# Differential-attention score loop reworked to issue heads in pairs, with two score slots per PSUM bank and reordered transposes, value products and square sums

A Trainium2 kernel in raw Bass, reviewed for correctness before it was run.

## The reference

~~~python
import math
import jax
import jax.numpy as jnp
from jax import lax
import numpy as np
D_MODEL = 1024
BATCH = 1
SEQ = 256
DEPTH = 2
DEC_BATCH = 1
DEC_SEQ = 64
PAST_LEN = 128
CHUNK = 64
Q_BLOCK = 128
EPS = 1e-6
ROPE_THETA = 10000.0
H_A = 4
DK_A = 48
DV_A = 96
GATE_RANK = 16
GATE_TAU = 16.0
W_B = 256
CONV_W = 3
H_C = 4
D_C = 48
DV_C = 2 * D_C
MIX_WIDTH = H_A * DV_A + W_B + H_C * DV_C
IN_SIZES = (H_A * DK_A, H_A * DK_A, H_A * DV_A, GATE_RANK, H_A * DV_A,
            W_B, W_B, W_B, H_C * 2 * D_C, H_C * 2 * D_C, H_C * DV_C)
N_IN = sum(IN_SIZES)
D_FF = 2816
N_EXPERTS = 8
TOP_K = 2
D_FF_E = 3584
N_DENSE = (DEPTH + 1) // 2
N_MOE = DEPTH // 2
kernel_name = 'hymba_gla_conv_diffattn_streaming_step'
F32 = jnp.float32
def rmsnorm(x, g):
    x32 = x.astype(F32)
    y = x32 * lax.rsqrt(jnp.mean(x32 * x32, axis=-1, keepdims=True) + EPS)
    return (y * g.astype(F32)).astype(x.dtype)
def rope(x, pos):
    half = x.shape[-1] // 2
    inv_freq = ROPE_THETA ** (-jnp.arange(half, dtype=F32) / half)
    ang = pos.astype(F32)[:, None] * inv_freq[None, :]
    cos = jnp.cos(ang)[None, :, None, None, :]
    sin = jnp.sin(ang)[None, :, None, None, :]
    x32 = x.astype(F32)
    x1, x2 = x32[..., :half], x32[..., half:]
    return jnp.concatenate([x1 * cos - x2 * sin, x2 * cos + x1 * sin], axis=-1).astype(x.dtype)
def split_cols(proj):
    outs, off = [], 0
    for n in IN_SIZES:
        outs.append(proj[..., off:off + n])
        off += n
    return outs
def gla_chunk(s0, q, k, v, lg):
    q32, k32, v32 = q.astype(F32), k.astype(F32), v.astype(F32)
    b = jnp.cumsum(lg.astype(F32), axis=1)
    L = q.shape[1]
    causal = jnp.tril(jnp.ones((L, L), dtype=bool))
    diff = b[:, :, None] - b[:, None, :]
    decay = jnp.exp(jnp.where(causal[None, :, :, None, None], diff, -jnp.inf))
    att = jnp.einsum('bthd,bshd,btshd->bhts', q32, k32, decay)
    o = jnp.einsum('bhts,bshe->bthe', att, v32) + jnp.einsum('bthd,bhde->bthe', q32 * jnp.exp(b), s0)
    b_last = b[:, -1]
    k_dec = k32 * jnp.exp(b_last[:, None] - b)
    s1 = jnp.exp(b_last)[..., None] * s0 + jnp.einsum('bshd,bshe->bhde', k_dec, v32)
    return s1, o
def gla_recurrence(s0, q, k, v, lg):
    B, L = q.shape[:2]
    if L <= CHUNK:
        s1, o = gla_chunk(s0, q, k, v, lg)
        return o, s1
    n = L // CHUNK
    def to_chunks(a):
        return jnp.moveaxis(a.reshape((B, n, CHUNK) + a.shape[2:]), 1, 0)
    def step(s, xs):
        return gla_chunk(s, *xs)
    s_last, o = lax.scan(step, s0, (to_chunks(q), to_chunks(k), to_chunks(v), to_chunks(lg)))
    o = jnp.moveaxis(o, 0, 1).reshape(B, L, H_A, DV_A)
    return o, s_last
def short_conv(bg, cg, hg, w_conv, buf):
    u = cg * hg
    up = jnp.concatenate([buf, u], axis=1)
    L = u.shape[1]
    y = w_conv[0] * up[:, 0:L]
    for j in range(1, CONV_W):
        y = y + w_conv[j] * up[:, j:j + L]
    return bg * y, up[:, -(CONV_W - 1):]
def diff_core(q, k, v, lam, mask):
    s = jnp.einsum('bqhcd,bkhcd->bhcqk', q, k, preferred_element_type=F32) * (D_C ** -0.5)
    if mask is not None:
        s = jnp.where(mask, s, -jnp.inf)
    p = jax.nn.softmax(s, axis=-1)
    a = p[:, :, 0] - lam * p[:, :, 1]
    return jnp.einsum('bhqk,bkhe->bqhe', a, v.astype(F32))
def diff_prompt(q, k, v, lam):
    B, S = q.shape[:2]
    nb = S // Q_BLOCK
    qb = jnp.swapaxes(q.reshape(B, nb, Q_BLOCK, H_C, 2, D_C), 0, 1)
    k_chunk = jnp.arange(S) // CHUNK
    def block(args):
        qi, i = args
        q_chunk = (i * Q_BLOCK + jnp.arange(Q_BLOCK)) // CHUNK
        mask = k_chunk[None, :] <= q_chunk[:, None]
        return diff_core(qi, k, v, lam, mask)
    o = lax.map(block, (qb, jnp.arange(nb)))
    return jnp.swapaxes(o, 0, 1).reshape(B, S, H_C, DV_C)
def swiglu(x, wg, wu, wd):
    return (jax.nn.silu(x @ wg) * (x @ wu)) @ wd
def moe_ffn(x, w_r, wg, wu, wd):
    B, L, D = x.shape
    xt = x.reshape(-1, D)
    logits = jnp.dot(xt, w_r, preferred_element_type=F32)
    top_v, top_i = lax.top_k(logits, TOP_K)
    w = jax.nn.softmax(top_v, axis=-1)
    gates = jnp.einsum('tk,tke->te', w, jax.nn.one_hot(top_i, N_EXPERTS, dtype=F32))
    y = jnp.zeros(xt.shape, F32)
    for e in range(N_EXPERTS):
        h = jax.nn.silu(xt @ wg[e]) * (xt @ wu[e])
        y = y + gates[:, e:e + 1] * jnp.dot(h, wd[e], preferred_element_type=F32)
    return y.astype(x.dtype).reshape(B, L, D)
def hybrid_layer(x, pos, gla_s0, conv_buf, k_past, v_past, lam_init,
                 g_mix, w_in, w_g2, b_g2, g_gla, w_conv, g_q, g_k,
                 lq1, lk1, lq2, lk2, g_sub, w_out, g_ffn, ffn):
    Bsz, L, _ = x.shape
    dt = x.dtype
    xn = rmsnorm(x, g_mix)
    qa, ka, va, ga, ra, bb, cb, hb, qc, kc, vc = split_cols(xn @ w_in)
    q = qa.reshape(Bsz, L, H_A, DK_A) * (DK_A ** -0.5)
    k = ka.reshape(Bsz, L, H_A, DK_A)
    v = va.reshape(Bsz, L, H_A, DV_A)
    lg = (jax.nn.log_sigmoid((ga @ w_g2 + b_g2).astype(F32)) / GATE_TAU).reshape(Bsz, L, H_A, DK_A)
    s0 = jnp.zeros((Bsz, H_A, DK_A, DV_A), F32) if gla_s0 is None else gla_s0.astype(F32)
    o_a, s1 = gla_recurrence(s0, q, k, v, lg)
    y_a = rmsnorm(o_a.astype(dt), g_gla).reshape(Bsz, L, H_A * DV_A) * jax.nn.silu(ra)
    buf0 = jnp.zeros((Bsz, CONV_W - 1, W_B), dt) if conv_buf is None else conv_buf
    y_b, buf1 = short_conv(bb, cb, hb, w_conv, buf0)
    lam = (jnp.exp(jnp.sum(lq1.astype(F32) * lk1.astype(F32)))
           - jnp.exp(jnp.sum(lq2.astype(F32) * lk2.astype(F32))) + lam_init)
    qd = rope(rmsnorm(qc.reshape(Bsz, L, H_C, 2, D_C), g_q), pos)
    kd = rope(rmsnorm(kc.reshape(Bsz, L, H_C, 2, D_C), g_k), pos)
    vd = vc.reshape(Bsz, L, H_C, DV_C)
    if k_past is None:
        o_c = diff_prompt(qd, kd, vd, lam)
    else:
        o_c = diff_core(qd, jnp.concatenate([k_past, kd], axis=1),
                        jnp.concatenate([v_past, vd], axis=1), lam, None)
    y_c = (rmsnorm(o_c.astype(dt), g_sub) * (1.0 - lam_init)).reshape(Bsz, L, H_C * DV_C)
    x = x + jnp.concatenate([y_a, y_b, y_c], axis=-1) @ w_out
    x = x + ffn(rmsnorm(x, g_ffn))
    return x, kd, vd, s1.astype(dt), buf1
def setup_inputs(seed: int = 0) -> dict:
    key = jax.random.key(seed)
    it = iter(list(jax.random.split(key, 32)))
    def nrm(shape, scale):
        return jax.random.normal(next(it), shape, F32) * scale
    def gain(shape):
        return 1.0 + 0.02 * jax.random.normal(next(it), shape, F32)
    return {
        'x_prompt': nrm((BATCH, SEQ, D_MODEL), 1.0),
        'x_sample': nrm((DEC_BATCH, DEC_SEQ, D_MODEL), 1.0),
        'state_gla': nrm((DEPTH, DEC_BATCH, H_A, DK_A, DV_A), 0.5),
        'state_conv': nrm((DEPTH, DEC_BATCH, CONV_W - 1, W_B), 1.0),
        'cache_k': nrm((DEPTH, DEC_BATCH, PAST_LEN, H_C, 2, D_C), 1.0),
        'cache_v': nrm((DEPTH, DEC_BATCH, PAST_LEN, H_C, DV_C), 1.0),
        'g_mix': gain((DEPTH, D_MODEL)),
        'w_in': nrm((DEPTH, D_MODEL, N_IN), D_MODEL ** -0.5),
        'w_g2': nrm((DEPTH, GATE_RANK, H_A * DK_A), GATE_RANK ** -0.5),
        'b_g2': nrm((DEPTH, H_A * DK_A), 0.1),
        'g_gla': gain((DEPTH, DV_A)),
        'w_conv': nrm((DEPTH, CONV_W, W_B), CONV_W ** -0.5),
        'g_q': gain((DEPTH, D_C)),
        'g_k': gain((DEPTH, D_C)),
        'lambda_q1': nrm((DEPTH, D_C), 0.1),
        'lambda_k1': nrm((DEPTH, D_C), 0.1),
        'lambda_q2': nrm((DEPTH, D_C), 0.1),
        'lambda_k2': nrm((DEPTH, D_C), 0.1),
        'g_sub': gain((DEPTH, DV_C)),
        'w_out': nrm((DEPTH, MIX_WIDTH, D_MODEL), MIX_WIDTH ** -0.5),
        'g_ffn': gain((DEPTH, D_MODEL)),
        'ffn_w_gate': nrm((N_DENSE, D_MODEL, D_FF), D_MODEL ** -0.5),
        'ffn_w_up': nrm((N_DENSE, D_MODEL, D_FF), D_MODEL ** -0.5),
        'ffn_w_down': nrm((N_DENSE, D_FF, D_MODEL), D_FF ** -0.5),
        'w_router': nrm((N_MOE, D_MODEL, N_EXPERTS), D_MODEL ** -0.5),
        'moe_w_gate': nrm((N_MOE, N_EXPERTS, D_MODEL, D_FF_E), D_MODEL ** -0.5),
        'moe_w_up': nrm((N_MOE, N_EXPERTS, D_MODEL, D_FF_E), D_MODEL ** -0.5),
        'moe_w_down': nrm((N_MOE, N_EXPERTS, D_FF_E, D_MODEL), D_FF_E ** -0.5),
    }
def reference(x_prompt, x_sample, state_gla, state_conv, cache_k, cache_v,
              g_mix, w_in, w_g2, b_g2, g_gla, w_conv, g_q, g_k,
              lambda_q1, lambda_k1, lambda_q2, lambda_k2, g_sub, w_out, g_ffn,
              ffn_w_gate, ffn_w_up, ffn_w_down, w_router, moe_w_gate, moe_w_up, moe_w_down):
    pos_p = jnp.arange(x_prompt.shape[1])
    pos_s = cache_k.shape[2] + jnp.arange(x_sample.shape[1])
    hp, hs = x_prompt, x_sample
    kp, vp, sp, cp = [], [], [], []
    ks, vs, ss, cs = [], [], [], []
    for l in range(DEPTH):
        lam_init = 0.8 - 0.6 * math.exp(-0.3 * l)
        i = l // 2
        if l % 2 == 0:
            def ffn(z, i=i):
                return swiglu(z, ffn_w_gate[i], ffn_w_up[i], ffn_w_down[i])
        else:
            def ffn(z, i=i):
                return moe_ffn(z, w_router[i], moe_w_gate[i], moe_w_up[i], moe_w_down[i])
        shared = (g_mix[l], w_in[l], w_g2[l], b_g2[l], g_gla[l], w_conv[l], g_q[l], g_k[l],
                  lambda_q1[l], lambda_k1[l], lambda_q2[l], lambda_k2[l], g_sub[l], w_out[l], g_ffn[l], ffn)
        hp, k_, v_, s_, c_ = hybrid_layer(hp, pos_p, None, None, None, None, lam_init, *shared)
        kp.append(k_); vp.append(v_); sp.append(s_); cp.append(c_)
        hs, k_, v_, s_, c_ = hybrid_layer(hs, pos_s, state_gla[l], state_conv[l],
                                          cache_k[l], cache_v[l], lam_init, *shared)
        ks.append(k_); vs.append(v_); ss.append(s_); cs.append(c_)
    return (hp, hs, jnp.stack(kp), jnp.stack(vp), jnp.stack(sp), jnp.stack(cp),
            jnp.stack(ks), jnp.stack(vs), jnp.stack(ss), jnp.stack(cs))
_drawn_inputs = setup_inputs
def setup_inputs(seed=0):
    import zlib
    import numpy as np
    out = dict(_drawn_inputs(seed))
    spreads = {}
    factors = {'g_gla': 8.863, 'g_sub': 4.133, 'g_ffn': 3.105}
    for name, (base, spread) in spreads.items():
        noise = np.random.default_rng([zlib.crc32(name.encode()), seed]).standard_normal(out[name].shape)
        drawn = base * np.exp(spread * noise) if base else spread * noise
        out[name] = jnp.asarray(drawn.astype(out[name].dtype))
    for name, factor in factors.items():
        out[name] = (out[name] * factor).astype(out[name].dtype)
    return out
~~~

## The kernel before

This version passed the check below.

Parts that the change does not touch are left out, as marked.

~~~python
from contextlib import ExitStack
from itertools import zip_longest
import numpy as np
import concourse.bass as bass
from concourse import mybir
F32 = mybir.dt.float32
FR = mybir.dt.float32r
BF = mybir.dt.bfloat16
I32 = mybir.dt.int32
U32 = mybir.dt.uint32
ALU = mybir.AluOpType
ACT = mybir.ActivationFunctionType
AX_X = mybir.AxisListType.X
P = 128
D = 1024
KB = D // P
SEQ, DEC, PAST = 256, 64, 128
T = SEQ + DEC
TILES = [(0, 128), (128, 128), (256, 64)]
NT = len(TILES)
CH = 64
CHUNKS = [(0, 0), (0, 64), (1, 0), (1, 64), (2, 0)]
H = 4
DK = 48
DV = 96
HW = 64
GR = 16
DEPTH = 2
EPS = 1e-6
FF = 2816
FB = FF // P
NE = 8
FE = 3584
FC = FE // 512
FEB = FE // P
MAXB = 3
LAM0 = [0.8 - 0.6 * float(np.exp(-0.3 * l)) for l in range(DEPTH)]
SC = DK ** -0.5
QA, KA, VA, GA, RA = 0, 192, 384, 768, 784
BB, CB, HB = 1168, 1424, 1680
QC, KC, VC = 1936, 2320, 2704
CONST = {}
# ... lines 43 to 47 left out
CONST_W = _at
CUT = KB * P
CR = 3
RING = 3
SLOT = 2 * CUT
HALF = FB // 2
UNITS = []
CUTS = []
# ... lines 56 to 83 left out
QN = {c[2:]: q for q, c in enumerate(CUTS)}
LAST_CUT = {c[0]: q for q, c in enumerate(CUTS)}
N_IN = 25
NWO = KB // 2
# ... lines 88 to 91 left out
WO_RING = "SSTDCCTO"
DN_RING = "SSODCCTT"
XT_RING = "CTCTSSOD"
def is_last_row_cut(c):
    return (c[2] == "wo" and c[5] == NWO - 1) or (c[2] == "d" and c[4] == HALF - 1)
ROW_CUTS = [q for q, c in enumerate(CUTS) if c[2] in ("wo", "d") and not is_last_row_cut(c)]
PIECE = 2048
UE = 3 * FC
NP = 2 * UE
PR = 7
SR = 3
assert 2 * NP % PR == 0 and 2 * NP % SR == 0 and PR * PIECE >= RING * SLOT
STRAIGHT = NE // 2 - 1
PSLOT = [6] + [(len(UNITS) + j) % RING for j in range(RING)] + [3, 4, 5]
AWAY = 100000.0
WIDE = FC // 2
GROUPS = [(8 * _g, 4, (2 * _g, 2 * _g + 1)) for _g in range(WIDE)] + [(8 * WIDE, 2, (FC - 1,))]
HT_AT = [_a + 2 * _n + 5 + _i for _a, _n, _ms in GROUPS[:-1] for _i in range(2)] + [4 * FC + 7]
SILU_AT = {_a + _n - 1 + SR: (_a + _n, _ms) for _a, _n, _ms in GROUPS}
GATED_AT = {_a + 2 * _n - 1 + SR: (_a + 2 * _n, _ms) for _a, _n, _ms in GROUPS}
# ... lines 112 to 115 left out
X_AT = NP - 3
HEADS = NT * H
FILL = [("vc", 2), ("va", 0), ("va", 1), ("va", 2), ("bb", 0), ("bb", 1), ("cb", 0), ("cb", 1), ("hb", 0), ("hb", 1), ("ra", 0), ("ra", 1)]
Q_FILL = 12
JOBS = {r: [] for r in "CTSOD"}
JOBS["T"] += [("par",)]
for _k in range(KB):
    JOBS[XT_RING[_k]].append(("xt", _k))
JOBS["T"] += [("bcast", 0), ("bcast", 1)]
for _l in range(DEPTH):
    JOBS["C"] += [c[2:] for c in CUTS[KC0[_l]:KC0[_l] + N_IN]]
    JOBS["C"] += [("yc", _l, t) for t in range(NT)]
    JOBS["T"] += [("tok", "kc", _l, 0), ("tok", "kc", _l, 1)] + [("par2",)] * (_l == 0) + [("tok", "kc", _l, 2)]
    JOBS["T"] += [("tok", "qc", _l, c) for c in range(3)]
    JOBS["T"] += [("pk", _l), ("kt", _l, 0), ("kt", _l, 1), ("kt", _l, 2), ("qt", _l, 0), ("tok", "vc", _l, 0)]
    for _n in range(HEADS + 2):
        if _n == HEADS:
            JOBS["T"].append(("hist", _l))
        if _n >= 2:
            JOBS["T"].append(("at", _l, _n - 2))
        if _n in (0, 1):
            JOBS["T"] += [("tok", "vc", _l, _n + 1), ("qt", _l, _n + 1)]
        if _n in (2, 3, 4):
            JOBS["T"] += [("kd", _l, _n - 2), ("tok", "va", _l, _n - 2)]
    JOBS["T"].append(("ya", _l, 2))
    JOBS["S"] += [("s", _l, n) for n in range(HEADS)] + [("ya", _l, 0), ("ya", _l, 1)]
    JOBS["O"] += [("oc", _l, t) for t in range(NT)]
    JOBS["D"] += [("ss", 2 * _l)] * _l + [("R", 2 * _l), ("gl", _l, 0), ("gl", _l, 1), ("att", _l, 0), ("att", _l, 1)]
    JOBS["D"] += [("U", _l, 0), ("U", _l, 1), ("oa", _l, 2), ("oa", _l, 0), ("oa", _l, 1), ("U", _l, 2)]
    for _o in range(KB):
        JOBS[WO_RING[_o]].append(("wo", _l, _o))
    if _l == 0:
        JOBS["D"] += [("ss", 1), ("R", 1)]
        for _f in range(FB):
            JOBS["C"].append(("g", _f))
            JOBS["T"].append(("u", _f))
        for _o in range(KB):
            JOBS[DN_RING[_o]].append(("dT", _o))
JOBS["S"] += [("xk", t, 0) for t in range(NT)]
JOBS["C"] += [("xk", t, 1) for t in range(NT)]
JOBS["D"] += [("lg",), ("lgr",), ("own",)]
JOBS["T"] += [("rk",), ("cnt",)]
class PsumRing:
    def __init__(self, banks, jobs, full, free):
        self.banks, self.full, self.free = banks, full, free
        self.n = {j: i for i, j in enumerate(jobs)}
        assert len(self.n) == len(jobs)
        self.count = len(jobs)
    def bank(self, job):
        return self.banks[self.n[job] % len(self.banks)]
# ... lines 166 to 184 left out
def build(nc, A, O):
    (y_p, y_s, k_p, v_p, gla_p, conv_p, k_s, v_s, gla_s, conv_s) = O
    hx = nc.dram_tensor("token_rows", (T, D), F32, kind="Internal").ap()
    table = nc.dram_tensor("slot_table", (P * MAXB * NE, 4), F32, kind="Internal").ap()
    with ExitStack() as ctx:
        def sb(name, shape, dt=F32, stack=ctx):
            return stack.enter_context(nc.sbuf_tensor(name, shape, dt))
        def sem(name):
            return ctx.enter_context(nc.semaphore(name))
        banks = [ctx.enter_context(nc.psum_tensor(f"bank{i}", [P, 512], F32)) for i in range(4)]
        score_banks = ctx.enter_context(nc.psum_tensor("bank45", [P, 2, 512], F32))
        banks += [score_banks[:, 0], score_banks[:, 1]]
        banks += [ctx.enter_context(nc.psum_tensor(f"bank{i}", [P, 512], F32)) for i in (6, 7)]
        scores_of = score_banks[:, :, 0:256]
        RC = PsumRing(banks[0:2], JOBS["C"], sem("C_full"), sem("C_free"))
        RT = PsumRing(banks[2:4], JOBS["T"], sem("T_full"), sem("T_free"))
        RS = PsumRing(banks[4:6], JOBS["S"], sem("S_full"), sem("S_free"))
        RO = PsumRing(banks[6:7], JOBS["O"], sem("O_full"), sem("O_free"))
        RD = PsumRing(banks[7:8], JOBS["D"], sem("D_full"), sem("D_free"))
        RING_OF = {"C": RC, "T": RT, "S": RS, "O": RO, "D": RD}
        layers = ExitStack()
        xT_lo = sb("xT_lo", [P, KB, T], FR, layers)
        Rb = sb("Rb", [P, T], F32, layers)
        layers.close()
        x = sb("x", [P, NT, D])
        before = ExitStack()
# ... lines 211 to 213 left out
        CG = sb("CG", [P, DEPTH, 2, NT, DK], F32, before)
        SG = sb("SG", [P, DEPTH, 2, NT, DK], F32, before)
# ... lines 216 to 267 left out
        S = sb("S", [P, len(CHUNKS) + 1, 2, DV], F32, front)
# ... lines 269 to 338 left out
        M = sb("M", [P, NT, NE])
# ... lines 340 to 412 left out
        NS = 12
# ... lines 414 to 420 left out
        def wait_cut_used(eng, q):
# ... lines 422 to 429 left out
            else:
                R = RT if c[2] == "u" else RC
# ... lines 432 to 454 left out
        HALVES = [slice(0, 512), slice(512, 1024)]
# ... lines 456 to 461 left out
        def _(sp):
# ... lines 463 to 502 left out
            wd_v = A["moe_w_down"][0].rearrange("e (c p b) n -> e c p b n", b=4, p=P)
            def pair(e, first, begin=False):
                for i in range(2 * NP):
                    h, q = divmod(i, NP)
# ... lines 507 to 516 left out
                    else:
                        sp.wait_ge(lo_ready, first + (i + 1))
                    if j < 2 * FC:
                        up, s, ms = gate_up(q)
# ... lines 521 to 542 left out
        def _(pool):
# ... lines 544 to 549 left out
            def rsqrt_scores(slot, rows, t):
                v, r, e = small_ss[0:rows, slot, 0:H], small_rs[0:rows, slot, 0:H], sm0e[0:rows]
                pool.wait_ge(RS.free, RS.emptied(("s", l, H * t + H - 1)))
                step(nc.gpsimd.tensor_tensor(e, sm0[0:rows, t], sm0[0:rows, t], ALU.mult))
                step(nc.gpsimd.tensor_scalar(e, e, EPS * DV, None, ALU.mult))
                pool.wait_ge(ss_ready, ss_count(l, "oc", t))
                step(nc.gpsimd.tensor_tensor(v, v, e, ALU.add))
                nc.gpsimd.tensor_tensor(r, v, half_neg[0:rows, 0:H], ALU.pow).then_inc(rs_ready, 1)
# ... lines 558 to 623 left out
            def history_out(l):
                pool.wait_ge(RT.free, RT.emptied(("hist", l)))
                for i, dst in enumerate((conv_p, conv_s)):
                    pool.dma_start(dst[l, 0].rearrange("j (b p) -> (j b) p", b=2), hrow[4 * i:4 * i + 4, :]).then_inc(cv_out, 16)
# ... lines 628 to 632 left out
            for l in range(DEPTH):
# ... lines 634 to 645 left out
                for what, t in heads_order:
# ... lines 647 to 655 left out
                    else:
                        rsqrt_scores(slot, rows, t)
                        if t < 2:
                            pool.wait_ge(RO.free, RO.emptied(("oc", l, t)))
                            scaled(slot, rows, H, Yc[0:rows, t], y_normed)
                states_out(l)
# ... lines 662 to 672 left out
            for t, (t0, rows) in enumerate(TILES):
                pool.wait_ge(RC.free, RC.emptied(("xk", t, 1)))
                pool.wait_ge(RS.free, RS.emptied(("xk", t, 0)))
                pool.dma_start(hx[t0:t0 + rows, :], x[0:rows, t, :]).then_inc(hx_out, 16)
            pool.dma_start(y_p[0].rearrange("(t p) d -> p t d", p=P), x[:, 0:2, :]).then_inc(rows_out, 16)
# ... lines 678 to 687 left out
            def gather():
                pool.indirect_dma_start(out=xg[:], out_offset=None, in_=hx[:, :], in_offset=bass.IndirectOffsetOnAxis(ap=idc[:, 0:1], axis=0),
                                        bounds_check=T - 1, oob_is_err=False).then_inc(xg_in, 16)
            def turn(n, first):
                pool.wait_ge(t_full, n * 9 + 2)
                if not first:
# ... lines 694 to 720 left out
        def _(act):
# ... lines 722 to 729 left out
            for name in ("g_q", "g_k", "lambda_q1", "lambda_k1", "lambda_q2", "lambda_k2"):
                n = DEPTH * A[name].shape[1]
                act.dma_start(brow[0:1, at:at + n], A[name].rearrange("l d -> (l d)").unsqueeze(0)).then_inc(brow_in, 16)
                at += n
            def hi(q):
# ... lines 735 to 791 left out
            for l in range(DEPTH):
# ... lines 793 to 815 left out
                def squares_oa(t):
# ... lines 817 to 822 left out
                    nc.scalar.copy(Ya[0:rows, t], b).then_inc(RD.free, 1)
                def squares_oc(t):
                    rows = TILES[t][1]
                    act.wait_ge(RO.full, RO.filled(("oc", l, t)))
                    squares(RO.bank(("oc", l, t))[0:rows, 0:384], rows)
                    nc.scalar.copy(Yc[0:rows, t], RO.bank(("oc", l, t))[0:rows, 0:384]).then_inc(RO.free, 1)
                def swish(b):
                    act.wait_ge(RC.free, RC.emptied(("ra", l, b)))
                    nc.scalar.activation(sraT[:, b], sraT[:, b], ACT.Silu).then_inc(sra_ready, 1)
                def probs(n):
                    t, h = divmod(n, H)
                    rows, keys = TILES[t][1], [128, 256, 192][t]
                    act.wait_ge(nm_ready, HEADS * l + n + 1)
                    if n >= 2:
                        act.wait_ge(am_ready, HEADS * l + n - 1)
                    s = scores_of
                    for c in range(2):
                        last = nc.scalar.activation(pe_[0:rows, n % 2, c, 0:keys], s[0:rows, c, 0:keys], ACT.Exp, bias=nm[0:rows, n % 2, c:c + 1],
                                                    accum_out=sm1[0:rows, n % 2:n % 2 + 1] if c else sm0[0:rows, t, h:h + 1])
                    last.then_inc(RS.free, 1)
                def probs_T(m):
                    t = m // H
                    rows = TILES[t][1]
                    act.wait_ge(RT.full, RT.filled(("at", l, m)))
                    b = RT.bank(("at", l, m)).rearrange("p (k n) -> p k n", k=4)
                    if t < 2:
                        nc.scalar.copy(aT[:, m % 2, 0:t + 1, :], b[:, 0:t + 1, :]).then_inc(RT.free, 1)
                    else:
# ... lines 851 to 886 left out
                hi(q0 + 13)
                heads_copy("kt", 2, kT)
                heads_copy("qt", 0, qT)
                hi(q0 + 14)
                if l:
                    act.wait_ge(v_out, 16 * 2)
                rows_copy("vc", 0, vc)
                for n in range(HEADS):
                    if n in (9, 10):
                        squares_oa(n - 9)
                    if n == 8:
                        squares_oa(2)
                    if n >= 2:
                        probs_T(n - 2)
                    if n in (6, 10):
                        squares_oc((n - 6) // 4)
                    probs(n)
                    if n == 0:
                        act.wait_ge(d_ready, 2 * l + 1)
                        decay_exp(ed, ed, 1.0 / 16)
                    if n in (0, 1):
                        rows_copy("vc", n + 1, vc)
                        heads_copy("qt", n + 1, qT)
                    if n in (2, 3, 4):
                        t = n - 2
                        rows = TILES[t][1]
                        copy_t(("kd", l, t), kdn[0:rows, t], RT.bank(("kd", l, t)).rearrange("p (r n) -> p r n", r=2)[0:rows, :, 0:P])
                        rows_copy("va", t, va)
# ... lines 915 to 929 left out
                swish(0)
                act.wait_ge(RT.full, RT.filled(("hist", l)))
                nc.scalar.copy(hrow, RT.bank(("hist", l))[0:8, 0:P]).then_inc(RT.free, 1)
                probs_T(HEADS - 2)
                hi(w0 + 1)
                swish(1)
# ... lines 936 to 1015 left out
            def row_squares(t):
# ... lines 1017 to 1020 left out
                nc.scalar.activation(hs[0:rows].rearrange("p m n -> p (m n)"), x[0:rows, t, :], ACT.Square,
                                     accum_out=small_ss[0:rows, rs_slot(1, "end", t), 0:1]).then_inc(rows_sq, 1)
            act.wait_ge(RS.free, RS.emptied(("wo", 1, WO_RING.rindex("S"))))
            act.wait_ge(k_out, 16 * 3 * DEPTH)
            x_copy(RS, 0, 0)
# ... lines 1026 to 1038 left out
            tb = [banks[4], banks[5]]
            def xg_hi(base, first, ks=range(KB)):
                for k in ks:
                    if k % 4 == 0:
# ... lines 1043 to 1056 left out
            def y_copy(ip, h):
# ... lines 1058 to 1060 left out
                nc.scalar.activation(ye[:, 512:1024], banks[7][:], ACT.Copy, scale=now_w[:, h % 2, 1:2]).then_inc(y_free, 1)
            def experts(count, ip, done):
                for i in range(done, count * NP):
                    h, q = divmod(i, NP)
# ... lines 1065 to 1073 left out
                    if q in SILU_AT:
# ... lines 1075 to 1078 left out
                        for j in ms:
                            m = FC * h + j
                            act.wait_ge(u_free, ip * (2 * FC) + max(m, 1))
                            nc.scalar.activation(hs[:, m % 2, :], banks[m % 2][:], ACT.Silu, scale=now_w[:, h % 2, 0:1]).then_inc(g_free, 1)
                    if q in HT_AT:
# ... lines 1084 to 1105 left out
        def _(dve):
            step = Steps(dve, dve_step)
            V = nc.vector
# ... lines 1109 to 1155 left out
            def R_copy(i):
                dve.wait_ge(RD.full, RD.filled(("R", i)))
                V.tensor_copy(Rb[:], RD.bank(("R", i))[:, 0:T]).then_inc(RD.free, 1)
                dve.wait_ge(RD.free, RD.emptied(("R", i)))
            def sum_squares(l, what, t, rows, groups):
                n = ss_count(l, what, t)
                dve.wait_ge(sq_ready, n)
                V.tensor_reduce(small_ss[0:rows, rs_slot(l, what, t), 0:groups],
                                sq[0:rows, (n - 1) % 2, :].rearrange("p (g d) -> p g d", g=groups), AX_X, ALU.add).then_inc(ss_ready, 1)
            dve.wait_ge(RT.free, RT.emptied(("par",)))
            x_lo(0, 0)
# ... lines 1167 to 1177 left out
            def lambdas():
# ... lines 1179 to 1181 left out
                step(V.tensor_tensor(lp[:, 1], bl[:, 2], bl[:, 3], ALU.mult))
                V.tensor_reduce(lamt[:], lp, AX_X, ALU.add).then_inc(lam_exp, 1)
            def neg_lambdas():
                dve.wait_ge(lam_exp, 2)
# ... lines 1186 to 1188 left out
            for l in range(DEPTH):
# ... lines 1190 to 1326 left out
                def state(i):
                    job = ("U", l, i)
                    dve.wait_ge(RD.full, RD.filled(job))
                    for c in ((0, 1), (2, 3), (4,))[i]:
                        U = RD.bank(job)[:, 2 * DV * (c % 2):2 * DV * (c % 2) + 2 * DV].rearrange("p (r d) -> p r d", r=2)
# ... lines 1332 to 1339 left out
                        step(V.scalar_tensor_tensor(out=S[:, c, 0], in0=S[:, prev, 0], scalar=ebc[:, 0, c, CH - 1:CH], in1=U[:, 0],
                                                    op0=ALU.mult, op1=ALU.add))
                        last = V.scalar_tensor_tensor(out=S[:, c, 1], in0=S[:, prev, 1], scalar=ebc[:, 1, c, CH - 1:CH], in1=U[:, 1],
                                                      op0=ALU.mult, op1=ALU.add)
                        if c == 2:
                            step(last)
                    last.then_inc(RD.free, 1)
                    dve.wait_ge(RD.free, RD.emptied(job))
                def most(n):
                    t = n // H
                    rows, keys = TILES[t][1], [128, 256, 192][t]
                    dve.wait_ge(RS.full, RS.filled(("s", l, n)))
                    V.tensor_reduce(nm[0:rows, n % 2], scores_of[0:rows, :, 0:keys], AX_X, ALU.max,
                                    negate=True).then_inc(nm_ready, 1)
                def differ(m):
                    t, h = divmod(m, H)
                    rows, keys = TILES[t][1], [128, 256, 192][t]
                    dve.wait_ge(RS.free, RS.emptied(("s", l, m)))
                    step(V.reciprocal(rc1[0:rows], sm1[0:rows, m % 2:m % 2 + 1]))
                    step(V.tensor_scalar(ratio[0:rows], rc1[0:rows], neglam[0:rows, l:l + 1], sm0[0:rows, t, h:h + 1], ALU.mult, ALU.mult))
                    if m >= 2:
                        dve.wait_ge(RT.full, RT.filled(("at", l, m - 2)))
                    V.scalar_tensor_tensor(out=am[0:rows, m % 2, 0:keys], in0=pe_[0:rows, m % 2, 1, 0:keys], scalar=ratio[0:rows],
                                           in1=pe_[0:rows, m % 2, 0, 0:keys], op0=ALU.mult, op1=ALU.add).then_inc(am_ready, 1)
                    dve.wait_ge(am_ready, HEADS * l + m + 1)
                for n in range(HEADS):
                    job = (FILL[n][0], l, FILL[n][1])
# ... lines 1367 to 1370 left out
                        differ(n - 1)
                    if n == 1:
                        decayed_keys()
                    if n in (4, 5):
                        causal(n - 4)
                    if n:
                        lo(q0 + Q_FILL + n + 1)
                    if n == 0:
                        decays()
                        rope("qc", 2)
                    if n == 2:
                        decayed_pairs()
                    if n == 7:
                        sum_squares(l, "oc", 0, TILES[0][1], H)
                    if n == 8:
                        sum_squares(l, "oa", 2, TILES[2][1], H)
                    if n == 9:
                        sum_squares(l, "oa", 0, TILES[0][1], H)
                    if n == 10:
                        sum_squares(l, "oa", 1, TILES[1][1], H)
                    if n in (9, 10):
                        convolve(n - 9)
                    if n == 11:
                        state(2)
                        sum_squares(l, "oc", 1, TILES[1][1], H)
                    if job[0] in ("vc", "va"):
                        to_rows(job)
                    elif job[0] == "bb":
                        by_R(job, bbs[:, job[2]], Rb[:])
                    elif job[0] == "cb":
                        by_R(job, cbs[:, job[2]], R2[:])
                    elif job[0] == "hb":
                        history(job[2])
                    else:
                        by_R(job, sraT[:, job[2]], Rb[:])
                lo(q0 + N_IN)
                def y_gated(k, R):
                    job = ("ya", l, k)
                    dve.wait_ge(sra_ready, 3 * l + k + 1)
                    dve.wait_ge(R.full, R.filled(job))
                    V.scalar_tensor_tensor(out=sraT[:, k], in0=R.bank(job)[:, 0:T], scalar=ycol(0, l, k), in1=sraT[:, k],
                                           op0=ALU.mult, op1=ALU.mult).then_inc(R.free, 1)
                    dve.wait_ge(R.free, R.emptied(job))
                    dve.nop().then_inc(ya_gated, 1)
                def y_low(i, k0, k1, src):
                    dve.wait_ge(yhi_ready, 7 * l + i + 1)
                    V.tensor_tensor(y_lo[:, k0:k1, :], src, y_hi[:, k0:k1, :].bitcast(F32), ALU.subtract).then_inc(ylo_ready, 1)
                def yc_low(t):
                    t0, rows = TILES[t]
# ... lines 1420 to 1424 left out
                    last.then_inc(RC.free, 1)
                differ(HEADS - 1)
                lo(q0 + N_IN + 1)
                y_gated(0, RS)
                y_gated(1, RS)
                by_R(("ra", l, 2), sraT[:, 2], Rb[:])
                y_low(0, 0, 1, sraT[:, 0:1])
                y_low(1, 1, 2, sraT[:, 1:2])
                gated_conv()
                dve.wait_ge(RT.free, RT.emptied(("at", l, HEADS - 1)))
                y_gated(2, RT)
                dve.wait_ge(RO.full, RO.filled(("oc", l, 2)))
                sum_squares(l, "oc", 2, TILES[2][1], H)
                y_low(2, 3, 5, yb)
                y_low(3, 2, 3, sraT[:, 2:3])
                rows = TILES[2][1]
                dve.wait_ge(rs_ready, rs_slot(l, "oc", 2) + 1)
                V.tensor_tensor(Yc[0:rows, 2].rearrange("p (g d) -> p g d", g=H), Yc[0:rows, 2].rearrange("p (g d) -> p g d", g=H),
                                small_rs[0:rows, rs_slot(l, "oc", 2), 0:H].unsqueeze(2).to_broadcast([rows, H, DV]), ALU.mult).then_inc(yc2_ready, 1)
                w0 = WO0[l]
                yc_low(0)
# ... lines 1446 to 1515 left out
            tb = [banks[4], banks[5]]
            def xg_lo(first, base, ks=range(KB)):
                for k in ks:
                    if k % 4 == 0:
                        dve.wait_ge(th_ready, base + (first + k // 4 + 1))
                    b = tb[(first + k // 4) % 2]
                    last = V.scalar_tensor_tensor(out=xgT_lo[:, k, :], in0=b[:, 128 * (k % 4):128 * (k % 4) + 128], scalar=gcol(3)[:, k:k + 1],
# ... lines 1523 to 1567 left out
            dve.wait_ge(RT.full, RT.filled(("cnt",)))
            V.tensor_reduce(cntm[0:1, 0:1], RT.bank(("cnt",))[0:1, 0:NE], AX_X, ALU.max).then_inc(RT.free, 1)
            first_lo(1)
            first_lo(2)
# ... lines 1572 to 1618 left out
            dve.nop().then_inc(u_free, 1)
            def experts(count, ip, done):
                for i in range(done, count * NP):
                    h, q = divmod(i, NP)
# ... lines 1623 to 1628 left out
                    if q in GATED_AT:
                        used, ms = GATED_AT[q]
                        dve.wait_ge(piece_used, ip * (2 * NP) + (NP * h + used + SR))
                        for j in ms:
                            m = FC * h + j
                            dve.wait_ge(g_free, ip * (2 * FC) + (m + 2))
                            dve.wait_ge(t_full, ip * 18 + (2 + 9 * h + max(j - 1, 0)))
                            V.scalar_tensor_tensor(out=hm[:, m % 2, :], in0=banks[2 + m % 2][:], scalar=now_w[:, h % 2, 0:1], in1=hs[:, m % 2, :],
                                                   op0=ALU.mult, op1=ALU.mult).then_inc(u_free, 1)
# ... lines 1638 to 1662 left out
        def _(pe):
            TE = nc.tensor
# ... lines 1665 to 1713 left out
            def spread_rstd(i):
# ... lines 1715 to 1718 left out
                last.then_inc(RD.full, 1)
            def warm_up(count):
                for _ in range(count):
                    mm(RD.bank(("xt", KB - 1))[:], warm[:, 0:P], warm[:], True, True)
# ... lines 1723 to 1734 left out
            for l in range(DEPTH):
# ... lines 1736 to 1787 left out
                heads_T(("kt", l, 1), 1, krope[:, 1])
                features(RC, ("vc", l, 0))
                pe.wait_ge(rope_ready, 6 * l + 3)
                heads_T(("kt", l, 2), 2, krope[:, 2])
                def first_queries():
                    pe.wait_ge(rope_ready, 6 * l + 4)
                    heads_T(("qt", l, 0), 0, qrope[:, 0])
                features(RC, ("vc", l, 1), None, first_queries)
                rows_T("vc", 0)
                def scores(n, c):
                    t, h = divmod(n, H)
                    t0, rows = TILES[t]
                    b = scores_of
                    q0 = HW * c
                    ends = slice(q0, q0 + DK + 2)
                    q = qT[ends, h, t0:t0 + rows]
                    if t < 2:
                        keys = P * (t + 1)
                        return mm(b[:, c, 0:keys], q, kT[ends, h, 0:keys], True, True)
                    mm(b[0:rows, c, 0:PAST], q, pkT[ends, h, :], True, True)
                    return mm(b[0:rows, c, PAST:PAST + DEC], q, kT[ends, h, SEQ:T], True, True)
                def decayed_T(t):
                    t0, rows = TILES[t]
                    b = RT.begin(pe, ("kd", l, t))
                    for r in range(2):
# ... lines 1813 to 1847 left out
                def recurrent(t, across):
# ... lines 1849 to 1853 left out
                    for c in range(rows // CH):
# ... lines 1855 to 1859 left out
                        if before >= 0:
                            for h in range(H):
                                r, q0 = h // 2, HW * (h % 2)
                                if across == (q0 != p0):
                                    work.append((b[p0:p0 + CH, DV * h:DV * h + DV], qb[q0:q0 + DK, r, a:a + CH], S[q0:q0 + DK, before, r, :]))
                        turns.append([(m, not across and i == 0, i == len(work) - 1 and across == (before >= 0)) for i, m in enumerate(work)])
                    for pair in zip_longest(*turns):
                        for turn in pair:
# ... lines 1868 to 1872 left out
                    else:
                        step.mark(last)
                def attended(m):
                    t, h = divmod(m, H)
                    rows = TILES[t][1]
                    pe.wait_ge(RT.free, RT.emptied(("at", l, m)))
                    b = RO.begin(pe, ("oc", l, t)) if h == 0 else RO.bank(("oc", l, t))
                    vs = [[(vc[:, 0], P)], [(vc[:, 0], P), (vc[:, 1], P)], [(pv, P), (vc[:, 2], DEC)]][t]
                    for i, (v, nk) in enumerate(vs):
                        last = mm(b[0:rows, DV * h:DV * h + DV], aT[0:nk, m % 2, i, 0:rows], v[0:nk, DV * h:DV * h + DV], i == 0, i == len(vs) - 1)
                    if h == H - 1:
                        last.then_inc(RO.full, 1)
                def differ_T(m):
                    t = m // H
                    rows = TILES[t][1]
                    pe.wait_ge(am_ready, HEADS * l + m + 1)
                    b = RT.begin(pe, ("at", l, m))
                    for i, nk in enumerate([[128], [128, 128], [128, 64]][t]):
                        last = tr(b[0:nk, 128 * i:128 * i + rows], am[0:rows, m % 2, 128 * i:128 * i + nk], rows)
                    last.then_inc(RT.full, 1)
                for n in range(HEADS):
                    if n % H == 0:
                        pe.wait_ge(RT.free, RT.emptied(("qt", l, n // H)))
                    pe.wait_ge(RS.free, RS.n["s", l, n])
                    scores(n, 0)
                    scores(n, 1).then_inc(RS.full, 1)
                    if n in (4, 5):
                        inner(n - 4, True)
                    if n in (6, 7):
                        update(n - 6, 2 * (n - 6) + 1)
                    if n in (8, 9, 10):
                        recurrent((n - 6) % 3, True)
                    if n >= 2:
                        differ_T(n - 2)
                    if n >= 3:
                        attended(n - 3)
                    features(RC, (FILL[n][0], l, FILL[n][1]))
                    if n in (0, 1):
                        rows_T("vc", n + 1)
                        pe.wait_ge(rope_ready, 6 * l + 5 + n)
                        heads_T(("qt", l, n + 1), n + 1, qrope[:, n + 1])
                    if n in (2, 3, 4):
                        pe.wait_ge(gk_ready, 2 * l + 1)
                        decayed_T(n - 2)
                        rows_T("va", n - 2)
                    if n in (3, 4):
                        pe.wait_ge(gk_ready, 2 * l + 2)
                        inner(n - 3, False)
                    if n in (5, 6, 10):
                        if n == 5:
# ... lines 1923 to 1929 left out
                def ya_T(R, k):
                    pe.wait_ge(y_normed, 5 * l + 4)
                    b = R.begin(pe, ("ya", l, k))
                    for t, (t0, rows) in enumerate(TILES):
                        last = tr(b[:, t0:t0 + rows], Ya[0:rows, t, P * k:P * k + P], rows)
# ... lines 1935 to 1940 left out
                        pe.wait_ge(yc2_ready, l + 1)
                    b = RC.begin(pe, ("yc", l, t))
                    for k in range(3):
                        last = tr(b[:, P * k:P * k + rows], Yc[0:rows, t, P * k:P * k + P], rows)
                    last.then_inc(RC.full, 1)
                def history_T():
                    pe.wait_ge(hist_ready, l + 1)
                    tr(RT.begin(pe, ("hist", l))[0:8, 0:P], hcol, P).then_inc(RT.full, 1)
                history_T()
                pe.wait_ge(RS.free, RS.emptied(("s", l, HEADS - 1)))
                ya_T(RS, 0)
                ya_T(RS, 1)
                differ_T(HEADS - 2)
                attended(HEADS - 3)
                features(RC, ("ra", l, 2))
                differ_T(HEADS - 1)
                attended(HEADS - 2)
                ya_T(RT, 2)
                yc_T(0)
                yc_T(1)
                attended(HEADS - 1)
                def y_ready(k):
                    if k < 5:
                        pe.wait_ge(ylo_ready, 4 * l + (1, 2, 4, 3, 3)[k])
                    else:
                        pe.wait_ge(RC.free, RC.emptied(("yc", l, 2)))
# ... lines 1967 to 1976 left out
                if l:
                    def x_rows(R, t, half):
# ... lines 1979 to 1984 left out
                        last.then_inc(R.full, 1)
                    x_rows(RS, 0, 0)
                    x_rows(RS, 1, 0)
                wo_cut(1, 3)
# ... lines 1989 to 2002 left out
            def logits(ks):
# ... lines 2004 to 2007 left out
                return last
            def filler(count):
                for _ in range(count):
                    mm(RO.banks[0][0:NE, 0:T], wr[:, 0, :], xR[:, 0, :], True, True)
# ... lines 2012 to 2021 left out
            x_rows(RC, 1, 1)
            pe.wait_ge(RO.free, RO.count)
            filler(1)
            pe.wait_ge(masks_ready, 2)
# ... lines 2026 to 2039 left out
            tb = [banks[4], banks[5]]
            def xg_T(first, base, halves=range(2)):
                for i in halves:
                    if base is None:
                        pe.wait_ge((x0_left, x0_right)[i], 1)
                    else:
                        pe.wait_ge(t_free, base + (first + i - 1))
                    for k in range(4):
                        last = tr(tb[(first + i) % 2][:, 128 * k:128 * k + 128], xg[:, 512 * i + 128 * k:512 * i + 128 * k + 128], P)
                    last.then_inc(t_full, 1)
            pe.wait_ge(G_ready, 1)
            pe.wait_ge(RS.free, RS.count)
            pe.wait_ge(RC.free, RC.count)
            pe.wait_ge(RT.free, RT.count)
            for half in range(2):
                for t, (t0, rows) in enumerate(TILES):
# ... lines 2056 to 2059 left out
            pe.nop().then_inc(piece_used, SR)
            def experts(count, ip, first=False):
                for i in range(count * NP):
                    h, q = divmod(i, NP)
# ... lines 2064 to 2081 left out
                    if q == 4 * FC:
                        if first and h == 0:
                            pe.wait_ge(RO.free, RO.count)
                            pe.wait_ge(now_ready, 1)
                        pe.wait_ge(y_free, ip * 2 + (h + 1))
# ... lines 2087 to 2153 left out
_INS = ['x_prompt', 'x_sample', 'state_gla', 'state_conv', 'cache_k', 'cache_v', 'g_mix', 'w_in', 'w_g2', 'b_g2', 'g_gla',
        'w_conv', 'g_q', 'g_k', 'lambda_q1', 'lambda_k1', 'lambda_q2', 'lambda_k2', 'g_sub', 'w_out', 'g_ffn',
        'ffn_w_gate', 'ffn_w_up', 'ffn_w_down', 'w_router', 'moe_w_gate', 'moe_w_up', 'moe_w_down']
_OUTS = [(1, SEQ, D), (1, DEC, D), (DEPTH, 1, SEQ, H, 2, DK), (DEPTH, 1, SEQ, H, DV), (DEPTH, 1, H, DK, DV), (DEPTH, 1, 2, 256),
         (DEPTH, 1, DEC, H, 2, DK), (DEPTH, 1, DEC, H, DV), (DEPTH, 1, H, DK, DV), (DEPTH, 1, 2, 256)]
def _constants():
    c = np.zeros((P, CONST_W + MAXB * NE * 4), np.float32)
    def at(name):
        a, w = CONST[name]
        return c[:, a:a + w]
# ... lines 2164 to 2179 left out
    at("attm")[:] = np.tile((p % CH)[:, None] <= np.arange(CH)[None, :], (1, H))
# ... lines 2181 to 2186 left out
def kernel(**inputs):
# ... lines 2188 to 2192 left out
    aps = {name: nc.dram_tensor(name, a.shape, mybir.dt.from_np(a.dtype), kind="ExternalInput").ap() for name, a in arrays.items()}
    outs = [nc.dram_tensor(f"out_{i}", shape, F32, kind="ExternalOutput").ap() for i, shape in enumerate(_OUTS)]
# ... lines 2195 to 2198 left out
~~~

## The change

The score matmuls of two consecutive heads are issued back to back. Heads alternate between the lower and upper 256 columns of the two score banks, so TensorE pays one round trip with VectorE and ScalarE per pair instead of one per head. The transposes of the differenced probabilities and the value products are grouped the same way, and the cross-tile GLA matmuls go either behind the pair or behind the feature matmul. The T-ring job list, ScalarE's copies and VectorE's square sums are moved to match the new order.

~~~diff
--- before.py
+++ after.py
@@ -127,18 +127,16 @@
     JOBS["C"] += [("yc", _l, t) for t in range(NT)]
     JOBS["T"] += [("tok", "kc", _l, 0), ("tok", "kc", _l, 1)] + [("par2",)] * (_l == 0) + [("tok", "kc", _l, 2)]
     JOBS["T"] += [("tok", "qc", _l, c) for c in range(3)]
     JOBS["T"] += [("pk", _l), ("kt", _l, 0), ("kt", _l, 1), ("kt", _l, 2), ("qt", _l, 0), ("tok", "vc", _l, 0)]
-    for _n in range(HEADS + 2):
-        if _n == HEADS:
-            JOBS["T"].append(("hist", _l))
-        if _n >= 2:
-            JOBS["T"].append(("at", _l, _n - 2))
+    for _n in range(HEADS):
+        if _n % 2 and _n >= 3:
+            JOBS["T"] += [("at", _l, _n - 3), ("at", _l, _n - 2)]
         if _n in (0, 1):
             JOBS["T"] += [("tok", "vc", _l, _n + 1), ("qt", _l, _n + 1)]
         if _n in (2, 3, 4):
             JOBS["T"] += [("kd", _l, _n - 2), ("tok", "va", _l, _n - 2)]
-    JOBS["T"].append(("ya", _l, 2))
+    JOBS["T"] += [("hist", _l), ("at", _l, HEADS - 2), ("at", _l, HEADS - 1), ("ya", _l, 2)]
     JOBS["S"] += [("s", _l, n) for n in range(HEADS)] + [("ya", _l, 0), ("ya", _l, 1)]
     JOBS["O"] += [("oc", _l, t) for t in range(NT)]
     JOBS["D"] += [("ss", 2 * _l)] * _l + [("R", 2 * _l), ("gl", _l, 0), ("gl", _l, 1), ("att", _l, 0), ("att", _l, 1)]
     JOBS["D"] += [("U", _l, 0), ("U", _l, 1), ("oa", _l, 2), ("oa", _l, 0), ("oa", _l, 1), ("U", _l, 2)]
@@ -194,9 +192,9 @@
         banks = [ctx.enter_context(nc.psum_tensor(f"bank{i}", [P, 512], F32)) for i in range(4)]
         score_banks = ctx.enter_context(nc.psum_tensor("bank45", [P, 2, 512], F32))
         banks += [score_banks[:, 0], score_banks[:, 1]]
         banks += [ctx.enter_context(nc.psum_tensor(f"bank{i}", [P, 512], F32)) for i in (6, 7)]
-        scores_of = score_banks[:, :, 0:256]
+        scores_of = [score_banks[:, :, 256 * (n % 2):256 * (n % 2) + 256] for n in range(HEADS)]
         RC = PsumRing(banks[0:2], JOBS["C"], sem("C_full"), sem("C_free"))
         RT = PsumRing(banks[2:4], JOBS["T"], sem("T_full"), sem("T_free"))
         RS = PsumRing(banks[4:6], JOBS["S"], sem("S_full"), sem("S_free"))
         RO = PsumRing(banks[6:7], JOBS["O"], sem("O_full"), sem("O_free"))
@@ -834,9 +832,9 @@
                     rows, keys = TILES[t][1], [128, 256, 192][t]
                     act.wait_ge(nm_ready, HEADS * l + n + 1)
                     if n >= 2:
                         act.wait_ge(am_ready, HEADS * l + n - 1)
-                    s = scores_of
+                    s = scores_of[n]
                     for c in range(2):
                         last = nc.scalar.activation(pe_[0:rows, n % 2, c, 0:keys], s[0:rows, c, 0:keys], ACT.Exp, bias=nm[0:rows, n % 2, c:c + 1],
                                                     accum_out=sm1[0:rows, n % 2:n % 2 + 1] if c else sm0[0:rows, t, h:h + 1])
                     last.then_inc(RS.free, 1)
@@ -895,12 +893,13 @@
                     if n in (9, 10):
                         squares_oa(n - 9)
                     if n == 8:
                         squares_oa(2)
-                    if n >= 2:
+                    if n % 2 and n >= 3:
+                        probs_T(n - 3)
                         probs_T(n - 2)
-                    if n in (6, 10):
-                        squares_oc((n - 6) // 4)
+                    if n in (7, 11):
+                        squares_oc((n - 7) // 4)
                     probs(n)
                     if n == 0:
                         act.wait_ge(d_ready, 2 * l + 1)
                         decay_exp(ed, ed, 1.0 / 16)
@@ -1348,9 +1347,11 @@
                 def most(n):
                     t = n // H
                     rows, keys = TILES[t][1], [128, 256, 192][t]
                     dve.wait_ge(RS.full, RS.filled(("s", l, n)))
-                    V.tensor_reduce(nm[0:rows, n % 2], scores_of[0:rows, :, 0:keys], AX_X, ALU.max,
+                    if n and n % 2 == 0:
+                        dve.wait_ge(RS.free, RS.emptied(("s", l, n - 1)))
+                    V.tensor_reduce(nm[0:rows, n % 2], scores_of[n][0:rows, :, 0:keys], AX_X, ALU.max,
                                     negate=True).then_inc(nm_ready, 1)
                 def differ(m):
                     t, h = divmod(m, H)
                     rows, keys = TILES[t][1], [128, 256, 192][t]
@@ -1379,11 +1380,10 @@
                         decays()
                         rope("qc", 2)
                     if n == 2:
                         decayed_pairs()
-                    if n == 7:
+                    if n == 8:
                         sum_squares(l, "oc", 0, TILES[0][1], H)
-                    if n == 8:
                         sum_squares(l, "oa", 2, TILES[2][1], H)
                     if n == 9:
                         sum_squares(l, "oa", 0, TILES[0][1], H)
                     if n == 10:
@@ -1391,9 +1391,8 @@
                     if n in (9, 10):
                         convolve(n - 9)
                     if n == 11:
                         state(2)
-                        sum_squares(l, "oc", 1, TILES[1][1], H)
                     if job[0] in ("vc", "va"):
                         to_rows(job)
                     elif job[0] == "bb":
                         by_R(job, bbs[:, job[2]], Rb[:])
@@ -1403,8 +1402,9 @@
                         history(job[2])
                     else:
                         by_R(job, sraT[:, job[2]], Rb[:])
                 lo(q0 + N_IN)
+                sum_squares(l, "oc", 1, TILES[1][1], H)
                 def y_gated(k, R):
                     job = ("ya", l, k)
                     dve.wait_ge(sra_ready, 3 * l + k + 1)
                     dve.wait_ge(R.full, R.filled(job))
@@ -1796,9 +1796,9 @@
                 rows_T("vc", 0)
                 def scores(n, c):
                     t, h = divmod(n, H)
                     t0, rows = TILES[t]
-                    b = scores_of
+                    b = scores_of[n]
                     q0 = HW * c
                     ends = slice(q0, q0 + DK + 2)
                     q = qT[ends, h, t0:t0 + rows]
                     if t < 2:
@@ -1889,25 +1889,38 @@
                     b = RT.begin(pe, ("at", l, m))
                     for i, nk in enumerate([[128], [128, 128], [128, 64]][t]):
                         last = tr(b[0:nk, 128 * i:128 * i + rows], am[0:rows, m % 2, 128 * i:128 * i + nk], rows)
                     last.then_inc(RT.full, 1)
-                for n in range(HEADS):
-                    if n % H == 0:
+                def pair_scores(first, count):
+                    for n in range(first, first + count):
                         pe.wait_ge(RT.free, RT.emptied(("qt", l, n // H)))
-                    pe.wait_ge(RS.free, RS.n["s", l, n])
-                    scores(n, 0)
-                    scores(n, 1).then_inc(RS.full, 1)
+                    pe.wait_ge(RS.free, RS.n["s", l, first])
+                    for n in range(first, first + count):
+                        scores(n, 0)
+                        last = scores(n, 1)
+                    last.then_inc(RS.full, count)
+                def crossing(n):
                     if n in (4, 5):
                         inner(n - 4, True)
                     if n in (6, 7):
                         update(n - 6, 2 * (n - 6) + 1)
                     if n in (8, 9, 10):
                         recurrent((n - 6) % 3, True)
-                    if n >= 2:
-                        differ_T(n - 2)
-                    if n >= 3:
-                        attended(n - 3)
+                for n in range(HEADS):
+                    if n == 0:
+                        pair_scores(0, 1)
+                    if n % 2:
+                        pair_scores(n, 2 if n < HEADS - 1 else 1)
+                        crossing(n)
+                        if n >= 5:
+                            attended(n - 5)
+                            attended(n - 4)
+                        if n >= 3:
+                            differ_T(n - 3)
+                            differ_T(n - 2)
                     features(RC, (FILL[n][0], l, FILL[n][1]))
+                    if n % 2 == 0:
+                        crossing(n)
                     if n in (0, 1):
                         rows_T("vc", n + 1)
                         pe.wait_ge(rope_ready, 6 * l + 5 + n)
                         heads_T(("qt", l, n + 1), n + 1, qrope[:, n + 1])
@@ -1949,10 +1962,11 @@
                 history_T()
                 pe.wait_ge(RS.free, RS.emptied(("s", l, HEADS - 1)))
                 ya_T(RS, 0)
                 ya_T(RS, 1)
+                attended(HEADS - 4)
+                attended(HEADS - 3)
                 differ_T(HEADS - 2)
-                attended(HEADS - 3)
                 features(RC, ("ra", l, 2))
                 differ_T(HEADS - 1)
                 attended(HEADS - 2)
                 ya_T(RT, 2)
~~~

## The check

The check is the build for the chip, then a run in the instruction-level simulator with its race detector on. The run must end, and the outputs must be finite and agree with the reference within bounds. The ways it can end:

A. it passes
B. a data race: two accesses to the same memory (SBUF, PSUM or DRAM) that nothing orders, a PSUM bank conflict among them
C. a semaphore race: a wait that different increments can meet, or an increment or clear that is not ordered with a wait and can change what the wait sees
D. deadlock or hang: instructions wait on each other for ever, whether the build finds the cycle, the simulator stops, or the run times out
E. NaN or inf turns up in an output or on the way
F. wrong values: finite, but they differ from the reference by more than the check allows
G. a read of memory that was never written or still holds another tile's data, or an access out of bounds
H. the build refuses the kernel: no space, an operand or instruction that the hardware rules do not allow, or a check of the builder such as low-precision accumulation
I. the chip stops the program with an error

## The review, before the run

**Score banks 4 and 5.** TensorE writes them, VectorE (`most`) reads them, then ScalarE (`probs`) reads them. Slots are `256 * (n % 2)` and the widest key count is 256, so the halves do not overlap.
- Before a pair, TensorE waits `RS.free` for `RS.n["s", l, first]`, so every earlier head is drained from both banks.
- The halves still share a bank, and the PSUM page says two engines in one bank and quadrant collide even at disjoint columns. The danger is `most(n+1)` beside `probs(n)`. For even n the new `dve.wait_ge(RS.free, RS.emptied(("s", l, n - 1)))` closes it. For odd n, `RS.full` itself follows TensorE's wait for head n-1.
- `probs(n)` waits `nm_ready`, so it follows `most(n)`. The `RS.free` and `RS.full` waits above protect `nm[n % 2]` against `probs(n-2)`.
- Map c=0 always goes to bank 4 from row tile 0, and c=1 to bank 5 from row tile 64. No two row tiles share a bank. Every score matmul starts and stops its own group, so clearing written bits loses no sum.

**RS counts.** `RS.full` rises 1 + 5·2 + 1 = 12 per layer, matching 12 jobs. An odd head's wait is met by the increment of two, which comes after both heads. A step above one already exists on a nop (`piece_used, SR`); here it is on a matmul, a small build risk.

**T ring order.** The job list gives: vc1, qt1, vc2, qt2, kd0, va0, at0, at1, kd1, va1, kd2, va2, at2, at3, then at4/5, 6/7, 8/9, hist, at10, at11, ya2. TensorE's begins follow it: `differ_T(0)`, `differ_T(1)` precede `decayed_T(1)` at n=3. ScalarE's visible copies follow the same order.

**aT reuse.** `probs_T(m)` overwrites `aT[m % 2]`, read by `attended(m-2)`. Each odd trip from 5 on issues `attended(n-5)`, `attended(n-4)` before `differ_T(n-3)`, `differ_T(n-2)`. The tail runs `attended(8)`, `attended(9)` before `differ_T(10)`. `RT.full` for m therefore covers the old reads.

**am, pe_, sm1.** `differ(m)` waits `RT.full` of at m-2; `probs(n)` waits `am_ready` for `differ(n-2)`. Both are unchanged and still exact.

**Deadlock, worked for odd n.**
- TensorE's pair needs `probs(n-1)`.
- `differ_T(n-2)` needs `differ(n-2)`, from VectorE's trip n-1.
- `attended(n-4)` needs ScalarE's copy from trip n-2.
- VectorE's `differ(n-1)` needs at n-3, which TensorE issues before `features`.

All of these point backwards.

**Even n.** `features` now precedes `crossing`. It needs `lo` from VectorE's trip n-1 and the C bank from trip n-2. `causal(0)` at n=4 then waits for `inner(0, True)` behind that feature, without a cycle. The single-bank D ring holds if `state(0)` and `state(1)` sit in VectorE trips 6 and 7; those lines are hidden, and the old order points to the same trips. This is the place that deserves the least trust.

**Cross-tile matmuls.** A score pair or a feature still separates each non-crossing pass from its crossing pass. Consecutive D jobs are separated by the ring's free wait.

**O ring.** `attended(3)` finishes oc 0 at n=7, and `squares_oc(0)` runs in ScalarE's trip 7 before `probs(7)`. `attended(4)` at n=9 begins after that release. oc 1 finishes at n=11, `squares_oc(1)` frees it in that trip, and `attended(8)` follows in the tail.

**Square sums.** ScalarE and VectorE both keep the order oc0, oa2, oa0, oa1, oc1, oc2, so `ss_count` parity and slots hold. `squares_oa(0)` reuses oc0's buffer after VectorE's trip 8, which needs nothing later. The old schedule already needed an explicit wait on that reuse: `squares_oc(1)` followed the oa0 sum with no other ordering.

**Query reads.** `pair_scores` waits for `qt` of both heads, including the tile changes at 3/4 and 7/8. Shapes, dtypes and arithmetic are unchanged.

Chances: A 86%, B 4%, C 2%, D 4%, E 0.5%, F 1%, G 0.5%, H 1.5%, I 0.5%.

Forecast: A

## The result

The version passed the check. It also gave the right result on a Trainium2 chip.

## An earlier try

An earlier version of this change failed with a data race:

~~~text
PsumBankConflict: PSUM bank conflict (core 0): DVE READ(bank45) and the earlier Activation READ(bank45) both use PSUM bank 4, partitions 0-31, and nothing orders them: the earlier instruction is Activation instruction #85 and engine DVE is only synchronized with Activation instructions through #80. Two engines may not access one 2048-byte PSUM bank within the same 32-partition quadrant at the same time, reads included and whether or not their bytes overlap (here partitions 0-127 on Activation and 0-127 on DVE): the bank is one single-ported RAM per partition and the hardware does not arbitrate. On trn2 the NEFF runs to completion and NRT reports TRAINIUM_NC_ERROR_TYPE_PSUM_COLLISION (NRT_EXEC_COMPLETED_WITH_ERR, code 1004), a colliding read can return corrupted data and a colliding Activation or DVE write is mostly dropped; measured for every pairing of a PE write, an Activation read or write and a DVE read or write in one block, clean across quadrants and across banks. Order the two with a semaphore wait, or put them on different banks. (neuron-cc's scheduler fences such pairs, in a pass concourse does not run; Tile serializes the accesses to each PSUM bank.)
[cut]
~~~

From that version to this one:

~~~diff
--- before.py
+++ after.py
@@ -1342,18 +1342,20 @@
                                                       op0=ALU.mult, op1=ALU.add)
                         if c == 2:
                             step(last)
                     last.then_inc(RD.free, 1)
                     dve.wait_ge(RD.free, RD.emptied(job))
                 def most(n):
                     t = n // H
                     rows, keys = TILES[t][1], [128, 256, 192][t]
                     dve.wait_ge(RS.full, RS.filled(("s", l, n)))
+                    if n and n % 2 == 0:
+                        dve.wait_ge(RS.free, RS.emptied(("s", l, n - 1)))
                     V.tensor_reduce(nm[0:rows, n % 2], scores_of[n][0:rows, :, 0:keys], AX_X, ALU.max,
                                     negate=True).then_inc(nm_ready, 1)
                 def differ(m):
                     t, h = divmod(m, H)
                     rows, keys = TILES[t][1], [128, 256, 192][t]
                     dve.wait_ge(RS.free, RS.emptied(("s", l, m)))
                     step(V.reciprocal(rc1[0:rows], sm1[0:rows, m % 2:m % 2 + 1]))
                     step(V.tensor_scalar(ratio[0:rows], rc1[0:rows], neglam[0:rows, l:l + 1], sm0[0:rows, t, h:h + 1], ALU.mult, ALU.mult))
                     if m >= 2:
~~~

## Which parts matter

Each of these was run through the same check:

- the change without its part at lines 131 to 140 (from `for _n in range(HEADS + 2):`) of the kernel before: deadlocked ("DeadlockException: Deadlock detected! / simulate(): machine quiescent with 21 timeline(s) still parked — deadlock: /   core 0 I-108: parked on SemWait { wait: SyncWait { sync_type: semaphore, id: 142, ant_name: Some("cut_lo_ready"), wait_mode: sem_ge_imm, wait_value: Some(18), wait_reg: None }, receive_overhead_ns: 0 }")
- the change without its part at lines 1893 to 1954 (from `for n in range(HEADS):`) of the kernel before: deadlocked ("DeadlockException: Deadlock detected! / simulate(): machine quiescent with 18 timeline(s) still parked — deadlock: /   core 0 I-108: parked on SemWait { wait: SyncWait { sync_type: semaphore, id: 142, ant_name: Some("cut_lo_ready"), wait_mode: sem_ge_imm, wait_value: Some(18), wait_reg: None }, receive_overhead_ns: 0 }")

## Why

**Banks 4 and 5, VectorE beside ScalarE.** This is the riskiest place, and a run decides it. Two heads now lie in one bank pair, in columns chosen by `256 * (n % 2)`. Disjoint columns do not help, because the conflict goes by bank and quadrant.

The pairs are (1,2), (3,4), up to (9,10), with heads 0 and 11 alone. For an odd `n`, TensorE has waited on `pe.wait_ge(RS.free, RS.n["s", l, first])`, so `RS.full` already implies that `probs(n-1)` has finished. For an even `n` from 2 on, the one step `last.then_inc(RS.full, count)` releases both heads. `RS.full` then says nothing about `probs(n-1)`.

The added wait `dve.wait_ge(RS.free, RS.emptied(("s", l, n - 1)))` supplies that order. The earlier try lacked only these two lines and stopped with `PsumBankConflict` between a DVE read and an earlier Activation read of bank 4.

The wait closes no cycle. The printed waits of `probs(n-1)` are on `most(n-1)` and `differ(n-3)`, both earlier in VectorE's program; for the work ahead of it on ScalarE, partly left out of the print, the run that ended speaks.

**Banks 4 and 5, TensorE beside the readers.** Within a pair, `RS.full` rises only on the last matmul, so no reader starts while the second head is being written. An increment per head would let `most(first)` read a bank that TensorE still writes (not run). The steps sum to 1 + 5·2 + 1 = 12 per layer, one per score job.

**T ring order.** `RT` has two banks, and a job's bank and counts come from its place in `JOBS["T"]`. TensorE's order and the list must therefore agree. Both part-removal runs deadlocked. The traces below assume that `begin` waits for the job two places back to be emptied and that `filled` is the job's index plus one; those bodies are not printed.

- **Old list, new loop.** TensorE begins kd0 and then va0 in trip 2, before at0 in trip 3, while the list puts at0 first. ScalarE's kd0 copy waits for one more fill than TensorE has made. TensorE's next step, va0, waits for one more release than ScalarE has given. Each holds the other.
- **New list, old loop.** In trip 2, `differ_T(0)` stands before `decayed_T(0)` in TensorE's program. at0's place in the list makes its `begin` wait for kd0 to be emptied, and kd0 is begun only by the later `decayed_T(0)`. TensorE waits on its own later work.

**aT reuse.** `probs_T(m)` overwrites `aT[m % 2]`, which `attended(m-2)` reads. `attended(n - 5)` and `attended(n - 4)` come before the transposes in each odd trip from 5 on, and `attended(HEADS - 4)` comes before `differ_T(HEADS - 2)` in the tail. The fill of `at` m then covers the old read. With the transposes first, nothing visible would order the two (not run).

**O ring and ScalarE.** `attended(3)` runs in TensorE's trip 7, after `pair_scores(7, 2)`, which needs `probs(6)`. On ScalarE, `squares_oc(0)` now stands in trip 7, after `probs(6)`. Left in trip 6, it would stand before `probs(6)` while waiting for `attended(3)`: a deadlock (not run).

**Not settled.** Both deadlock messages print one parked wait, `cut_lo_ready` at 18. They do not show which wait blocked first, so the two traces above are inferred. The single-bank D ring depends on lines left out, and only the pass speaks for it.

## On a chip

This version also gave the right result on a Trainium2 chip, as the result states, so little is left open for it. The Trainium skill, "PSUM — Partial Sum Buffer", says that colliding reads near the edge of the overlap window can return wrong data without the error being raised. A chip run that raises no error would therefore not prove the bank order by itself; the printed wait and the race detector speak for it.

## The review in hindsight

The forecast was right. The deciding step was in the first section: 'The danger is `most(n+1)` beside `probs(n)`', followed by the exact line that closes it for an even n. The earlier try failed at just that place, so the review had found the change's sharpest point without a run.

It also wrote out the T list and set TensorE's `begin` calls against it. The two part-removal runs show that this agreement is needed.

One phrase is loose. 'All of these point backwards' does not mean an earlier trip each time: for odd n, `differ(n-1)` needs the transpose of n-3, which TensorE issues in the same trip n. As far as the printed lines show, TensorE reaches that transpose without anything from VectorE later than trip n-1, so the conclusion stands.

Its place of least trust was the D ring. The runs shown put the weight on the score banks and the T order instead.

## What to carry to other kernels

When one semaphore step comes to release two units of work, ask which ordering the old step per unit gave for free. Here it kept VectorE's read behind ScalarE's previous read of the same bank, and an explicit wait had to replace it. Count a PSUM bank and quadrant as shared even when the columns are disjoint and both accesses are reads. When a ring numbers its jobs from a list, change the list, the issuing order and the consumers' order together: leaving out either of the first two deadlocked here.
